# A change to a kernel

A Trainium2 kernel in raw Bass. Each change is traced through the code before it is run; then its result is given, and at the end why.

## The inputs

From the reference program:

~~~python
D_MODEL = 1024
BATCH = 1
SEQ = 512
DEPTH = 2
CHUNK = 64
N_MEM = 256
N_MIXERS = 4
EPS = 1e-6
ROPE_THETA = 10000.0
A_EXPAND = 128
A_HEADS = D_MODEL // A_EXPAND
A_KDIM = A_EXPAND
A_VDIM = D_MODEL // A_HEADS
A_WIDTH = A_HEADS * A_KDIM
B_KERNEL = 31
B_WIDTH = D_MODEL
C_HEAD_DIM = 64
C_Q_HEADS = D_MODEL // C_HEAD_DIM
C_GROUP = 8
C_KV_HEADS = C_Q_HEADS // C_GROUP
C_WINDOW = 128
C_WINDOW_CHUNKS = C_WINDOW // CHUNK
C_Q_WIDTH = C_Q_HEADS * C_HEAD_DIM
C_KV_WIDTH = C_KV_HEADS * C_HEAD_DIM
D_HEAD_DIM = 64
D_HEADS = D_MODEL // D_HEAD_DIM
D_WIDTH = D_HEADS * D_HEAD_DIM
D_QBLOCK = 128
X_HEADS = 4
X_HEAD_DIM = 128
X_WIDTH = X_HEADS * X_HEAD_DIM
MIX_WIDTH = D_MODEL
OUT_IN = MIX_WIDTH + X_WIDTH
A_IN = 4 * A_WIDTH + X_WIDTH
B_IN = 2 * B_WIDTH + X_WIDTH
C_IN = C_Q_WIDTH + 2 * C_KV_WIDTH + X_WIDTH
D_IN = 3 * D_WIDTH + D_HEADS + X_WIDTH
FFN_HIDDEN = -(-8 * D_MODEL // (3 * 256)) * 256
kernel_name = "hybrid_interleaved_streaming_trunk"
~~~

## The kernel

This version passes the check below. Parts that the changes do not touch are left out, as marked.

~~~python
from contextlib import ExitStack
import concourse.bass as bass
from concourse import mybir
F32 = mybir.dt.float32
F32R = mybir.dt.float32r
U32 = mybir.dt.uint32
ALU = mybir.AluOpType
ACT = mybir.ActivationFunctionType
AX_X = mybir.AxisListType.X
P = 128
EPS = 1e-6
CHUNK = 1024
def trunk(nc, x, mem, g_mix, g_ffn, w_out, w_kv, w_gu, w_down, g_mem, g_fin,
          a_w, a_b, a_lb, a_on, b_w, b_b, b_dw, b_dwb, b_lng, b_lnb, out):
    S, D = x.shape[1], x.shape[2]
    M = mem.shape[1]
    KT = D // P
    ST = S // P
    MT = M // P
    XH = 4
    XW = XH * P
    NH = D // P
# ... lines 23 to 34 left out
    rounds, pos = [], 0
    for r in range(KT):
# ... lines 37 to 42 stand in the diff
             ("mix1", pos), ("out1", MIXT), ("gu1", 2 * FT), ("down1", FT)]
    first, NCH = {}, 0
# ... lines 45 to 56 left out
    vec_rows, col, at = [], {}, 0
# ... lines 58 to 66 left out
    at = 0
# ... lines 68 to 81 left out
    with ExitStack() as ctx:
        where = [nc.sbuf_base + (-nc.sbuf_base) % 64]
        def place(name, shape, dt=F32, at=None):
            size = 4
            for n in shape[1:]:
                size *= n
            at = at and at + (-at) % 32
            if at is None:
                at = where[0]
                where[0] += size + (-size) % 32
            return nc.alloc_sbuf_tensor_at(name, shape, dt, offset=at)
        def sem(name):
# ... lines 94 to 99 stand in the diff
        hc = place("hc", [P, 2, 6])
        small = place("small", [P, 128])
        xT = place("xT", [P, KT, S])
        at_xg = where[0]
# ... lines 104 to 109 left out
        msq = place("msq", [P, S])
        sqsum = place("sqsum", [P, S])
        sq = place("sq", [P, 2, S])
        xgt = place("xgt", [P, 2, S])
        evt = place("evt", [P, 2, S])
        at_kv = where[0]
# ... lines 116 to 120 left out
        arena = where[0]
# ... lines 122 to 125 left out
        at_val = where[0]
        val = place("val", [P, ST, D])
        at_heads = where[0]
# ... lines 129 to 132 left out
        at_tail = where[0]
        tb = place("tb", [P, S])
        vh = place("vh", [P, 2, ST, P])
# ... lines 136 to 138 left out
        att = place("att", [P, ST, S], at=at_kv)
        vbias = place("vbias", [P, D], at=at_tail)
        xq = place("xq", [P, XH, S], at=at_heads)
        prob = place("prob", [P, ST, M], at=at_heads + 4 * XH * S)
        probT = place("probT", [P, MT, S], at=at_heads + 4 * XH * S + 4 * ST * M)
        memH = place("memH", [P, KT, M], F32R, at=arena)
        memL = place("memL", [P, KT, M], F32R, at=arena + 4 * KT * M)
        mrow = place("mrow", [P, MT, D], at=arena + 8 * KT * M)
        xrow = place("xrow", [P, ST, D], at=arena + 8 * KT * M + 4 * MT * D)
        vrow = place("vrow", [P, 4, P], at=arena + 8 * KT * M + 4 * MT * D + 4 * ST * D)
        msc = place("msc", [P, MT, D], at=at_val)
        y = place("y", [P, KT, S], at=at_val)
        PU = PAD + S + 2
        upad = place("upad", [P, PU], at=at_tail)
        upH = place("upH", [P, PU], F32R, at=at_tail + 4 * PU)
        upL = place("upL", [P, PU], F32R, at=at_tail + 8 * PU)
# ... lines 155 to 160 stand in the diff
        dgL = place("dgL", [P, 2, NTE, P], F32R, at=at_mixL + 8 * NTE * P)
        dwh = place("dwh", [P, TAPS * KT], F32R, at=at_tail + 12 * PU + 8 * S)
        dwl = place("dwl", [P, TAPS * KT])
        orow = place("orow", [P, ST, D], at=at_val)
        yT = place("yT", [P, KT, S], at=at_xg)
        assert max(where[0], arena + 8 * FT * S) <= nc.sbuf_usable_end, (where, nc.sbuf_usable_end)
        ps = ctx.enter_context(nc.psum_tensor("ps", [P, 8, 512], F32))
# ... lines 168 to 184 left out
        stat_done = sem("stat_done")
        ms_ready = sem("ms_ready")
# ... lines 187 to 192 stand in the diff
        hc_ready = sem("hc_ready")
        h_act = sem("h_act")
# ... lines 195 to 202 left out
        act_step, act_lo = sem("act_step"), sem("act_lo")
        c_sig, c_u, c_uhi, c_ulo, c_tap, c_y = (sem("c_sig"), sem("c_u"), sem("c_uhi"), sem("c_ulo"), sem("c_tap"),
# ... lines 205 to 215 stand in the diff
            return base + i * k, base // 2 + i * (k // 2), base % 2
        @block.sync
        def _(sp):
# ... lines 219 to 230 left out
            for c in range(2 * XH):
# ... lines 232 to 236 left out
                if n == 1:
                    for t in range(ST):
                        sp.dma_start(xrow[:, t, :], x[0, t * P:(t + 1) * P, :]).then_inc(s_x, 16)
                    sp.dma_start(vbias[:, :], a_b[0:1, 2 * D:3 * D].partition_broadcast(P)[:, 0, :]).then_inc(s_vb, 16)
            for layer in range(2):
                if layer == 0:
                    n = first["xq0"]
                    for c in range(XH):
                        fetch((n + c, c % 2), columns(a_w[0], 4 * D + c * P), P)
                    n = first["val"]
                    for c in range(2 * GT):
                        fetch((n + c, c % 2), rows(a_w[0], 2 * (c % GT), 2 * D + 512 * (c // GT)), 512)
# ... lines 249 to 285 left out
            sp.wait_ge(s_out, 16 * ST)
        @block.gpsimd
        def _(pool):
            step = [0]
            def link(ins):
                step[0] += 1
                ins.then_inc(s_pool, 1)
                pool.wait_ge(s_pool, step[0])
# ... lines 294 to 296 left out
            nc.gpsimd.memset(ones[:, :], 1.0).then_inc(s_const, 1)
            link(nc.gpsimd.memset(mask[:, :, :], 0.0))
            link(nc.gpsimd.tensor_copy(mask[:, 0, :], ident[:, :]))
            for lv in range(1, MASKED):
# ... lines 301 to 306 left out
                link(nc.gpsimd.affine_select(out=odd, in_=odd, compare_op=ALU.is_ge, fill=0.0, base=L - 1,
                                             pattern=[[2 * L, nb], [0, L]], channel_multiplier=-1))
            nc.gpsimd.memset(small[:, 127:128], 0.0).then_inc(s_const, 1)
            def sum_squares(norm, k0, k1):
                for k in range(max(k0, 1), k1):
# ... lines 312 to 314 left out
                    nc.gpsimd.tensor_tensor(sqsum[:, :], sqsum[:, :], sq[:, k % 2, :], ALU.add).then_inc(sq_sum, 1)
            def lo(base, i=0, k=0):
                num, half, par = at_chunk(base, i, k)
                pool.wait_ge(hi_ready, num + 1)
                nc.gpsimd.tensor_tensor(wL[:, par, :], raw[:, par, :], wH[:, par, :].bitcast(F32),
                                        ALU.subtract).then_inc(lo_ready, 1)
# ... lines 321 to 331 left out
            for m in range(0, KT, KT // 2):
                pool.wait_ge(m_hi, KT + m + KT // 2)
                nc.gpsimd.tensor_tensor(memL[:, m:m + KT // 2, :], memN[:, m:m + KT // 2, :],
                                        memH[:, m:m + KT // 2, :].bitcast(F32), ALU.subtract).then_inc(m_lo, KT // 2)
            nc.gpsimd.memset(upad[:, 0:PAD], 0.0)
            nc.gpsimd.memset(upad[:, PAD + S:PU], 0.0).then_inc(s_zero, 1)
            pool.wait_ge(lo_ready, first["mix1"] + 2)
            pool.wait_ge(c_dw, 1)
# ... lines 340 to 348 stand in the diff
                n = pe_taps[r]
                for dg, weights, at in ((dgH, cst, col["dw"]), (dgL, dwl, 0)):
                    w = weights[:, at:at + TAPS * KT].rearrange("p (t k) -> p t k", k=KT)[:, TAPS - n:, r:r + 1]
                    ins = nc.gpsimd.tensor_tensor(dg[:, r % 2, 0:n, :], ident[:, :].unsqueeze(1).broadcast_to([P, n, P]),
                                                  w.broadcast_to([P, n, P]), ALU.mult)
                ins.then_inc(c_diag, 1)
            diagonals(0)
# ... lines 356 to 367 stand in the diff
        def _(act):
            def hi(base, i=0, k=0):
# ... lines 370 to 375 left out
                nc.scalar.activation(wH[:, par, :], raw[:, par, :], ACT.Copy).then_inc(hi_ready, 1)
            def prep(norm, k):
                done = KT * norm + k
                if norm < 4:
                    act.wait_ge(xg_ready, done + 1)
                    nc.scalar.activation(xgH[:, k, :], xgt[:, k % 2, :], ACT.Copy).then_inc(xg_hi, 1)
# ... lines 382 to 386 left out
                elif k >= 3:
                    act.wait_ge(sq_sum, (KT - 1) * norm + k - 2)
                nc.scalar.activation(sqsum[:, :] if k == 0 else sq[:, k % 2, :], xT[:, k, :],
                                     ACT.Square).then_inc(sq_ready, 1)
            def root(norm):
                act.wait_ge(ms_ready, norm + 1)
                if norm in (0, 4):
                    ins = nc.scalar.activation(small[:, 68:68 + ST], small[:, 64:64 + ST], ACT.Sqrt)
# ... lines 395 to 397 left out
                nc.scalar.activation(rinv[:, :], msq[:, :], ACT.Sqrt).then_inc(r_ready, 1)
            def attn_exp(layer, h):
# ... lines 400 to 403 left out
                for t in range(ST):
                    ins = nc.scalar.activation(prob[:, t, :], ps[:, 6 + t // 2, (t % 2) * M:(t % 2 + 1) * M], ACT.Exp,
# ... lines 406 to 411 stand in the diff
                if a:
                    act.wait_ge(xo_done, a)
                nc.scalar.activation(probT[:, :, :], ps[:, 4:6, :], ACT.Copy).then_inc(pt_ready, 1)
            def attn_out(layer, h):
                a = XH * layer + h
                act.wait_ge(xo_done, a + 1)
                nc.scalar.activation(mixH[:, KT + h, :], ps[:, 4, :], ACT.Copy).then_inc(xo_hi, 1)
# ... lines 419 to 421 left out
            for t in range(MT):
                nc.scalar.activation(msc[:, t, :], mrow[:, t, :], ACT.Square,
                                     accum_out=small[:, t:t + 1]).then_inc(m_ss, 1)
# ... lines 425 to 427 left out
            nc.scalar.activation(small[:, 4:4 + MT], small[:, 2:2 + MT], ACT.Sqrt).then_inc(m_inv, 1)
            for k in range(KT):
                act.wait_ge(m_g, k + 1)
                nc.scalar.activation(memH[:, k, :], memN[:, k, :], ACT.Copy).then_inc(m_hi, 1)
            act.wait_ge(lbc, 3 + NLB)
            nc.scalar.activation(small[:, 16:16 + NLB * NH], small[:, 16:16 + NLB * NH], ACT.Exp).then_inc(lbe, 1)
# ... lines 434 to 436 left out
            for layer in range(2):
                if layer == 0:
# ... lines 439 to 453 left out
                    def head_out(h):
                        act.wait_ge(o_done, h + 1)
                        nc.scalar.activation(osq[:, :], ps[:, 4, :], ACT.Square).then_inc(o_sq, 1)
                        act.wait_ge(o_ms, h + 1)
                        nc.scalar.activation(oinv[:, :], oinv[:, :], ACT.Sqrt).then_inc(o_inv, 1)
# ... lines 459 to 478 left out
                else:
                    def query_bias(c):
# ... lines 481 to 486 stand in the diff
                            if kind == "gate" and r > XH:
                                attn_pt(1, r - XH - 1)
                                attn_out(1, r - XH - 1)
                            if kind == "K":
                                act.wait_ge(chunk_done, first["mix1"] + pos + 1)
                                nc.scalar.activation(KTs[1][:, c, :], ps[:, 6 + c % 2, 0:M], ACT.Copy).then_inc(e_free, 1)
                            if kind == "V" and c == XH - 1:
                                act.wait_ge(chunk_done, first["mix1"] + pos + 1)
                                nc.scalar.activation(VMs[1][:, :, :], ps[:, 4:4 + MT, :], ACT.Copy).then_inc(kv_done, 1)
                            if kind == "value":
# ... lines 497 to 502 left out
                                nc.scalar.activation(gate[:, :], evt[:, 0, :], ACT.Sigmoid, bias=cst[:, b:b + 1]).then_inc(c_sig, 1)
# ... lines 504 to 506 left out
                                    attn_exp(1, r - XH)
                                act.wait_ge(c_u, r + 1)
# ... lines 509 to 514 stand in the diff
                    if layer == 0 and c == 0:
                        head_out(NH - 2)
                    if layer == 0 and c == 3:
                        head_out(NH - 1)
# ... lines 519 to 534 stand in the diff
                            if k >= 2:
                                act.wait_ge(mix_lo, NH + k - 1)
                            nc.scalar.activation(evt[:, k % 2, :], xgt[:, k % 2, :], ACT.Silu,
                                                 scale=cst[:, col["lng"] + k:col["lng"] + k + 1],
                                                 bias=cst[:, col["lnb"] + k:col["lnb"] + k + 1]).then_inc(c_act, 1)
                            act.wait_ge(c_act, k + 2)
                            nc.scalar.activation(mixH[:, k, :], evt[:, k % 2, :], ACT.Copy).then_inc(mix_hi, 1)
                    for k in {NG - 1: (0, 1), NG: (2, 3), 2 * NG - 1: range(GT, KT)}.get(c, ()):
                        prep(2 * layer + 1, k)
                def ffn(b, i):
# ... lines 545 to 551 left out
                    nc.scalar.activation(xgt[:, 0, :], evt[:, 0, :], ACT.Silu).then_inc(silu_ready, 1)
# ... lines 553 to 575 left out
                if layer == 0:
                    for m in range(0, KT, KT // 2):
                        nc.scalar.activation(memH[:, m:m + KT // 2, :], memN[:, m:m + KT // 2, :],
                                             ACT.Copy).then_inc(m_hi, KT // 2)
            root(4)
            act.wait_ge(r_ready, 5)
            for t in range(ST):
                act.wait_ge(f_tr, KT)
                nc.scalar.activation(orow[:, t, GT * P:].rearrange("p (k c) -> p k c", c=P), ps[:, GT:KT, t * P:(t + 1) * P],
                                     ACT.Copy, scale=small[:, 68 + t:69 + t]).then_inc(f_row2, 1)
        @block.vector
        def _(dve):
            V = nc.vector
            own = [0]
            def link(ins):
                own[0] += 1
                ins.then_inc(lbc, 1)
                dve.wait_ge(lbc, own[0])
            def lo(base, i=0, k=0):
# ... lines 595 to 598 left out
                V.tensor_tensor(wL[:, par, :], raw[:, par, :], wH[:, par, :].bitcast(F32),
                                ALU.subtract).then_inc(lo_ready, 1)
            def gain(norm, k):
                done = KT * norm + k
                if norm == 4:
                    dve.wait_ge(x_upd, done + 1)
                    V.tensor_scalar(yT[:, k, :], xT[:, k, :], cst[:, col["fin"] + k:col["fin"] + k + 1], None,
                                    ALU.mult).then_inc(f_y, 1)
# ... lines 607 to 612 left out
                V.tensor_scalar(xgt[:, k % 2, :], xT[:, k, :], cst[:, col[name] + k:col[name] + k + 1], None,
                                ALU.mult).then_inc(xg_ready, 1)
            def gain_lo(norm, k):
# ... lines 616 to 618 left out
                V.tensor_tensor(xgL[:, k, :], xgt[:, k % 2, :], xgH[:, k, :].bitcast(F32),
                                ALU.subtract).then_inc(xg_lo, 1)
            def renew(norm, ks):
                for k in ks:
                    V.tensor_tensor(xT[:, k, :], ps[:, k, :], xT[:, k, :], ALU.add).then_inc(x_upd, 1)
# ... lines 624 to 627 left out
            def mean_square(norm):
                dve.wait_ge(stat_done, norm + 1)
                if norm in (0, 4):
                    link(V.tensor_scalar(small[:, 64:64 + ST], ps[:, 7 if norm else 3, 0:ST], 1.0 / D, EPS, ALU.mult, ALU.add))
                    ins = V.reciprocal(small[:, 64:64 + ST], small[:, 64:64 + ST])
# ... lines 633 to 635 left out
                link(V.tensor_scalar(msq[:, :], ps[:, 4 if norm == 2 else 2, :], 1.0 / D, EPS, ALU.mult, ALU.add))
                V.reciprocal(msq[:, :], msq[:, :]).then_inc(ms_ready, 1)
            def scaled(par):
                return V.tensor_tensor(evt[:, par, :], ps[:, par, :], rinv[:, :], ALU.mult)
            def attn_max(layer, h):
                a = XH * layer + h
                dve.wait_ge(sc_done, a + 1)
                link(V.reduce_max(small[:, 88:88 + ST], ps[:, 6:8, :].rearrange("p b (t m) -> p (b t) m", m=M), AX_X))
                V.tensor_scalar(small[:, 80:80 + ST], small[:, 88:88 + ST], -XSCALE, None,
                                ALU.mult).then_inc(mx_ready, 1)
# ... lines 646 to 651 stand in the diff
                                ALU.mult).then_inc(p_norm, 1)
            def attn_lo(layer, h):
                a = XH * layer + h
                dve.wait_ge(xo_hi, a + 1)
                V.tensor_tensor(mixL[:, KT + h, :], ps[:, 4, :], mixH[:, KT + h, :].bitcast(F32),
                                ALU.subtract).then_inc(xo_lo, 1)
            dve.wait_ge(m_ss, MT)
            link(V.tensor_scalar(small[:, 2:2 + MT], small[:, 0:MT], 1.0 / D, EPS, ALU.mult, ALU.add))
            V.reciprocal(small[:, 2:2 + MT], small[:, 2:2 + MT]).then_inc(m_ms, 1)
# ... lines 661 to 663 left out
            for t in range(MT):
                V.tensor_scalar(mrow[:, t, :], mrow[:, t, :], small[:, 4 + t:5 + t], None, ALU.mult).then_inc(m_row, 1)
# ... lines 666 to 668 left out
            for k in range(KT):
                dve.wait_ge(m_tr, k + 1)
                V.tensor_scalar(memN[:, k, :], ps[:, 4 + k % 4, 0:M], cst[:, col["mem"] + k:col["mem"] + k + 1],
                                None, ALU.mult).then_inc(m_g, 1)
                dve.wait_ge(m_hi, k + 1)
                V.tensor_tensor(memL[:, k, :], memN[:, k, :], memH[:, k, :].bitcast(F32),
                                ALU.subtract).then_inc(m_lo, 1)
            table = [cst[:, col[f"lb{r}"]:col[f"lb{r}"] + NH] for r in range(NLB)]
            shifted = small[:, 16:16 + NLB * NH].rearrange("p (r h) -> p r h", h=NH)
            top = small[:, 8:8 + NH]
            link(V.tensor_tensor(top, table[0], table[1], ALU.max))
            link(V.tensor_tensor(top, top, table[2], ALU.max))
            for r in range(NLB):
                link(V.tensor_tensor(shifted[:, r, :], table[r], top, ALU.subtract))
# ... lines 683 to 690 left out
            V.tensor_tensor(dwl[:, :], cst[:, col["dw"]:col["dw"] + TAPS * KT], dwh[:, :].bitcast(F32), ALU.subtract).then_inc(c_dw, 1)
# ... lines 692 to 703 left out
            for layer in range(2):
                if layer == 0:
# ... lines 706 to 717 left out
                    for h in range(XH):
# ... lines 719 to 723 left out
                        if c % GT == GT - 1:
                            dve.wait_ge(chunk_done, n + c + 1)
                            for t in range(ST):
                                V.scalar_tensor_tensor(out=val[:, t, 512 * (c // GT):512 * (c // GT + 1)], in0=ps[:, t, :],
                                                       scalar=small[:, 68 + t:69 + t],
                                                       in1=vbias[:, 512 * (c // GT):512 * (c // GT + 1)],
                                                       op0=ALU.mult, op1=ALU.add).then_inc(v_done, 1)
# ... lines 731 to 734 left out
                    def level(lv, h, q):
# ... lines 736 to 741 left out
                        if lv == 0:
                            V.tensor_tensor(A, A, fb[:, q, :], ALU.mult).then_inc(lv_ready, 1)
                        elif lv <= 8:
# ... lines 745 to 750 left out
                            ins = V.tensor_tensor(Be, Be, T[:, :, 1:2].broadcast_to([P, nb, L]), ALU.mult)
                            if lv <= 7:
                                ins = V.tensor_tensor(sums(lv), T[:, :, 0], T[:, :, 1], ALU.mult)
# ... lines 754 to 764 left out
                    def out_ms(h):
                        dve.wait_ge(o_stat, h + 1)
                        V.tensor_scalar(oinv[:, :], ps[:, 5, :], 1.0 / P, EPS, ALU.mult, ALU.add).then_inc(o_step, 1)
                        dve.wait_ge(o_step, 4 * h + 1)
                        V.reciprocal(oinv[:, :], oinv[:, :]).then_inc(o_ms, 1)
                    def out_split(h, q):
                        dve.wait_ge(o_inv, h + 1)
                        V.tensor_tensor(mixt[:, :], ps[:, 4, :], oinv[:, :], ALU.mult).then_inc(o_step, 1)
                        dve.wait_ge(o_step, 4 * h + 2)
                        V.scalar_tensor_tensor(out=mixt[:, :], in0=mixt[:, :], scalar=cst[:, col["a_on"]:col["a_on"] + 1],
                                               in1=gb[:, q, :], op0=ALU.mult, op1=ALU.mult).then_inc(o_step, 1)
                        dve.wait_ge(o_step, 4 * h + 3)
                        V.tensor_scalar(mixH[:, bass.ds(h, 1), :], mixt[:, :].unsqueeze(1), 1.0, None, ALU.mult).then_inc(o_step, 1)
                        dve.wait_ge(o_step, 4 * h + 4)
                        V.tensor_tensor(mixL[:, bass.ds(h, 1), :], mixt[:, :].unsqueeze(1),
                                        mixH[:, bass.ds(h, 1), :].bitcast(F32), ALU.subtract).then_inc(mix_lo, 1)
                    def head(b, i=0, k=0):
# ... lines 782 to 784 left out
                        V.tensor_scalar(hc[:, q, :].unsqueeze(2), headc[:, :, bass.ds(h, 1)], 1.0, None, ALU.mult).then_inc(hc_ready, 1)
                        if b == 0:
                            dve.wait_ge(xq_ready, XH)
                            dve.wait_ge(v_done, 2 * ST)
# ... lines 789 to 803 left out
                        V.tensor_scalar(vh[:, q, :, :], val[:, :, bass.ds(h * P, P)], 1.0, None, ALU.mult).then_inc(k_ready, 1)
                    def forget(h, q):
                        dve.wait_ge(hc_ready, h + 1)
                        dve.wait_ge(h_act, 3 * h + 1)
                        V.tensor_scalar(fb[:, q, :], fb[:, q, :], hc[:, q, 5:6], hc[:, q, 4:5], ALU.mult, ALU.add).then_inc(t_ready, 1)
                        dve.wait_ge(t_ready, h + 1)
                        V.tensor_scalar(kb[:, q, :], fb[:, q, :], -1.0, 1.0, ALU.mult, ALU.add)
# ... lines 811 to 815 left out
                else:
                    tapped = [0]
                    def taps(r, t0, t1):
                        for t in range(t0, t1):
                            w = cst[:, col["dw"] + t * KT + r:col["dw"] + t * KT + r + 1]
                            u = upad[:, t:t + S]
# ... lines 822 to 831 stand in the diff
                        dve.wait_ge(c_tap, tapped[0])
                        dve.wait_ge(c_pe, r + 1)
                        V.tensor_tensor(y[:, r, :], ps[:, tap_bank(r), :], y[:, r, :], ALU.add).then_inc(c_y, 1)
# ... lines 835 to 838 left out
                    for r in range(KT):
# ... lines 840 to 850 left out
                        if r > XH:
                            attn_lo(1, r - XH - 1)
# ... lines 853 to 859 stand in the diff
                        dve.wait_ge(c_u, r + 1)
# ... lines 861 to 874 stand in the diff
                                dve.wait_ge(chunk_done, first["mix1"] + pos + 1)
# ... lines 876 to 881 stand in the diff
                    if layer == 0 and c < 3:
                        for lv in range(4 * c, min(4 * c + 4, LV)):
# ... lines 884 to 891 left out
                    if c == 0:
                        dve.wait_ge(lo_ready, n + c + 2)
# ... lines 894 to 914 stand in the diff
                                                ALU.subtract).then_inc(mix_lo, 1)
                        if c == 2:
                            dve.wait_ge(mix_hi, KT)
                            V.tensor_tensor(mixL[:, KT - 1, :], evt[:, (KT - 1) % 2, :], mixH[:, KT - 1, :].bitcast(F32),
                                            ALU.subtract).then_inc(mix_lo, 1)
# ... lines 920 to 923 left out
                def ffn(b, i):
# ... lines 925 to 943 left out
                    V.tensor_tensor(xgt[:, 1, :], evt[:, 1, :], xgt[:, 0, :], ALU.mult).then_inc(act_step, 1)
                    dve.wait_ge(act_step, 2 * m + 1)
                    V.tensor_scalar(actH[:, bass.ds(j, 1), :], xgt[:, 1, :].unsqueeze(1), 1.0, None, ALU.mult).then_inc(act_step, 1)
                    dve.wait_ge(act_step, 2 * m + 2)
                    V.tensor_tensor(actL[:, bass.ds(j, 1), :], xgt[:, 1, :].unsqueeze(1), actH[:, bass.ds(j, 1), :].bitcast(F32),
                                    ALU.subtract).then_inc(act_lo, 1)
# ... lines 950 to 973 left out
            for t in range(ST):
                V.tensor_scalar(orow[:, t, 0:GT * P].rearrange("p (k c) -> p k c", c=P), ps[:, 0:GT, t * P:(t + 1) * P],
                                small[:, 68 + t:69 + t], None, ALU.mult).then_inc(f_row, 1)
        @block.tensor
        def _(pe):
            mm = nc.tensor.matmul
# ... lines 980 to 1013 left out
            def stat(norm):
# ... lines 1015 to 1021 left out
                mm(ps[:, 4 if norm == 2 else 2, :], ones[:, :], sqsum[:, :], start=True, stop=True).then_inc(stat_done, 1)
# ... lines 1023 to 1026 left out
            def attn_scores(layer, h):
                a = XH * layer + h
                pe.wait_ge(xq_ready, a + 1)
                if a:
                    pe.wait_ge(p_norm, a)
# ... lines 1032 to 1035 left out
            def attn_turn(layer, h):
                a = XH * layer + h
                pe.wait_ge(p_norm, a + 1)
# ... lines 1039 to 1050 left out
            def tile_taps(r):
                pe.wait_ge(c_diag, r + 1)
                pe.wait_ge(c_ulo, r + 1)
                if r >= 2:
                    pe.wait_ge(c_y, r - 1)
# ... lines 1056 to 1059 left out
                ins.then_inc(c_pe, 1)
# ... lines 1061 to 1087 left out
            for c in range(2 * XH):
# ... lines 1089 to 1092 left out
                if c == 0:
                    pe.wait_ge(s_x, 16 * ST)
# ... lines 1095 to 1100 left out
            for layer in range(2):
# ... lines 1102 to 1107 left out
                if layer == 0:
# ... lines 1109 to 1112 left out
                    for c in range(2 * GT):
# ... lines 1114 to 1117 left out
                        if c == GT:
                            pe.wait_ge(v_done, ST)
# ... lines 1120 to 1131 left out
                    pe.wait_ge(v_done, 2 * ST)
# ... lines 1133 to 1163 left out
                    def head_stat(h, first_head):
# ... lines 1165 to 1167 left out
                        mm(ps[:, 5, :], ones[:, :], osq[:, :], start=True, stop=True).then_inc(o_stat, 1)
# ... lines 1169 to 1185 left out
                else:
                    pe.wait_ge(tile_free, tile0["mix1"])
                    for r in range(KT):
                        for pos, kind, c in rounds[r]:
                            num = first["mix1"] + pos
                            if kind in ("gate", "value"):
                                bank = int(kind == "value")
                                tile_chunk(num, tile0["mix1"] + 2 * r + bank, bank=bank, ready=2 if num == first["mix1"] else None)
                                if pos == 0:
                                    stat(2)
# ... lines 1196 to 1201 stand in the diff
                                if c == 0:
                                    pe.wait_ge(ms_ready, 3)
                                memory_values(num, c)
                            else:
                                e = c if kind == "K" else XH + c
                                if e >= 2:
                                    pe.wait_ge(e_free, e - 1)
                                mem_in = (memH, memL) if kind == "K" else None
                                if kind == "K" and c == 0:
                                    pe.wait_ge(m_lo, 2 * KT)
                                tile_chunk(num, None, bank=6 + c % 2, other=mem_in, width=M if mem_in else S)
                        if r >= XH:
                            if r == XH:
# ... lines 1215 to 1220 stand in the diff
                pe.wait_ge(tile_free, tile0[f"gu{layer}"])
                for c, (g, kp) in enumerate(out_order[layer]):
                    if kp >= KT // 2 and (layer, c) != (1, 1):
                        pe.wait_ge(xo_lo, XH * layer + 2 * (kp - KT // 2) + 2)
                    elif kp < KT // 2:
# ... lines 1226 to 1230 left out
                        beside = lambda p: head_stat(NH - 1, False) if p == 0 else None
                    if layer == 1 and c == 1:
# ... lines 1233 to 1247 stand in the diff
                stat(2 * layer + 1)
                tile_chunk(n + 1, t0 + 1)
# ... lines 1250 to 1301 left out
~~~

## The check

Each version is built for the chip and then run in the instruction-level simulator with its race detector on. The run must end, and the outputs must be finite and agree with the reference within bounds. A version can fail by a data race, a semaphore race, a deadlock, NaN or inf, wrong values, a read of memory that it has not written, or a refusal by the build. The simulator fills memory that was never written with NaN and refuses most reads of bytes that still belong to an earlier tile. The race detector takes semaphore waits and drains, with what follows from them, as order. Queue order serves between TensorE's matmuls and transposes, except in the row-tile case below; on another engine it does not order a compute instruction's write after an earlier compute instruction's read, whatever the distance. It also counts as data races, when nothing orders them, two engines on one PSUM bank and 32-partition quadrant, reads included; two matmuls from different row tiles of one tiling mode into one bank and quadrant; and two Pool instructions in which different Q7 cores both read or both write the same 16 partitions, the cores being counted from each operand's start partition. A wait on an engine's compute instruction covers its earlier compute instructions. Most reads of SBUF or PSUM bytes last written under another tensor's name are refused, padding included.

## Change 1, to the kernel above

~~~diff
--- before.py
+++ after.py
@@ -37,6 +37,8 @@
         kinds = [("gate", r), ("value", r)] + extra[r]
         rounds.append([(pos + i, kind, c) for i, (kind, c) in enumerate(kinds)])
         pos += len(kinds)
+    MID = KT // 2
+    centre = [[]] * 5 + [[0, 1], [2, 3, 4], [5, 6]]
     pe_taps = [4, 3, 3, 3, 7, 8, 8, 8]
     sizes = [("kv0", 2 * XH), ("xq0", XH), ("val", 2 * GT), ("head", 3 * NH),
              ("out0", MIXT), ("gu0", 2 * FT), ("down0", FT),
@@ -94,6 +96,7 @@
             return ctx.enter_context(nc.semaphore(name))
         ident = place("ident", [P, P])
         ones = place("ones", [P, P])
+        at_mask = where[0]
         mask = place("mask", [P, MASKED, P])
         cst = place("cst", [P, NCOL])
         headc = place("headc", [P, 6, NH])
@@ -155,6 +158,10 @@
         gate = place("gate", [P, S], at=at_tail + 12 * PU)
         mu = place("mu", [P, S], at=at_tail + 12 * PU + 4 * S)
         NTE = max(pe_taps)
+        ysum = mu
+        y2 = place("y2", [P, S], at=at_mask)
+        rsd = place("rsd", [P, S], at=at_mask)
+        mid = place("mid", [P, S], at=at_mask + 4 * S)
         at_mixL = arena + 4 * MIXT * S
         assert 16 * NTE * P <= 4 * KT * S
         dgH = place("dgH", [P, 2, NTE, P], F32R, at=at_mixL)
@@ -187,6 +194,7 @@
         r_ready = sem("r_ready")
         xq_ready = sem("xq_ready")
         sc_done, mx_ready, p_exp, p_norm = sem("sc_done"), sem("mx_ready"), sem("p_exp"), sem("p_norm")
+        p_inv = sem("p_inv")
         pt_done, pt_ready, xo_done, xo_hi, xo_lo = (sem("pt_done"), sem("pt_ready"), sem("xo_done"),
                                                     sem("xo_hi"), sem("xo_lo"))
         v_done = sem("v_done")
@@ -205,11 +213,16 @@
                                                 sem("c_y"))
         c_dw, c_diag, c_pe = sem("c_dw"), sem("c_diag"), sem("c_pe")
         e_free = sem("e_free")
-        c_pool, c_mu, c_cent, c_sq, c_var, c_act, c_norm = (sem("c_pool"), sem("c_mu"), sem("c_cent"), sem("c_sq"),
-                                                            sem("c_var"), sem("c_act"), sem("c_norm"))
+        c_sum = sem("c_sum")
+        c_mid_pe, c_mid = sem("c_mid_pe"), sem("c_mid")
+        c_cent, c_sq, c_sqs = sem("c_cent"), sem("c_sq"), sem("c_sqs")
+        c_mu, c_var, c_less = sem("c_mu"), sem("c_var"), sem("c_less")
+        c_act, c_norm = sem("c_act"), sem("c_norm")
         f_y, f_tr, f_row, f_row2, s_out = sem("f_y"), sem("f_tr"), sem("f_row"), sem("f_row2"), sem("s_out")
         block = ctx.enter_context(nc.Block())
         HEADS_LOOP = (NH - 2) // 2
+        def square_slot(k):
+            return (sq if k % 4 < 2 else xgt)[:, k % 2, :]
         def tap_bank(r):
             return 7 if r == KT - 1 else 2 + r % 2
         def at_chunk(base, i=0, k=0):
@@ -340,9 +353,19 @@
             def sum_tile(k):
                 pool.wait_ge(c_y, k + 1)
                 if k > 1:
-                    pool.wait_ge(c_pool, k - 1)
-                nc.gpsimd.tensor_tensor(mu[:, :], (y[:, 0, :] if k == 1 else mu[:, :]), y[:, k, :],
-                                        ALU.add).then_inc(c_pool, 1)
+                    pool.wait_ge(c_sum, k - 1)
+                nc.gpsimd.tensor_tensor(ysum[:, :], (y[:, 0, :] if k == 1 else ysum[:, :]), y[:, k, :],
+                                        ALU.add).then_inc(c_sum, 1)
+            def centre_tile(k):
+                pool.wait_ge(c_mid, 1)
+                pool.wait_ge(c_sum, k)
+                nc.gpsimd.tensor_tensor(y[:, k, :], y[:, k, :], mid[:, :], ALU.subtract).then_inc(c_cent, 1)
+            def square_sum(k):
+                pool.wait_ge(c_sq, k + 1)
+                if k > 1:
+                    pool.wait_ge(c_sqs, k - 1)
+                nc.gpsimd.tensor_tensor(sqsum[:, :], (square_slot(0) if k == 1 else sqsum[:, :]), square_slot(k),
+                                        ALU.add).then_inc(c_sqs, 1)
             def diagonals(r):
                 if r >= 2:
                     pool.wait_ge(c_pe, r - 1)
@@ -356,12 +379,27 @@
             for r in range(KT):
                 for pos, kind, c in rounds[r]:
                     lo(first["mix1"] + pos + 2)
-                    if kind == "gate" and r < KT - 1:
-                        diagonals(r + 1)
-                if r >= 3:
-                    sum_tile(r - 2)
-            sum_tile(KT - 2)
-            sum_tile(KT - 1)
+                    if kind == "gate":
+                        for k in (centre[r - 1] if r else []):
+                            if k:
+                                square_sum(k)
+                        if r == KT - 1:
+                            centre_tile(centre[r][0])
+                        else:
+                            for k in centre[r]:
+                                centre_tile(k)
+                            diagonals(r + 1)
+                        if r >= 2:
+                            sum_tile(r - 1)
+                        if r == KT - 1:
+                            for k in centre[r][1:]:
+                                centre_tile(k)
+                pool.wait_ge(c_uhi, r + 1)
+                if r:
+                    pool.wait_ge(c_pe, r)
+                nc.gpsimd.tensor_tensor(upL[:, :], upad[:, :], upH[:, :].bitcast(F32), ALU.subtract).then_inc(c_ulo, 1)
+            for k in centre[KT - 1]:
+                square_sum(k)
             sum_squares(3, 0, KT)
             sum_squares(4, 0, KT)
         @block.scalar
@@ -406,6 +444,11 @@
                                                bias=small[:, 80 + t:81 + t], scale=XSCALE,
                                                accum_out=small[:, 84 + t:85 + t])
                 ins.then_inc(p_exp, 1)
+                if layer:
+                    act.wait_ge(p_inv, h + 1)
+                    for t in range(ST):
+                        ins = nc.scalar.activation(prob[:, t, :], prob[:, t, :], ACT.Copy, scale=small[:, 92 + t:93 + t])
+                    ins.then_inc(p_norm, 1)
             def attn_pt(layer, h):
                 a = XH * layer + h
                 act.wait_ge(pt_done, a + 1)
@@ -481,6 +524,11 @@
                         act.wait_ge(e_free, XH + c + 1)
                         b = col["b_b"] + 2 * KT + c
                         nc.scalar.activation(xq[:, c, :], xgt[:, c % 2, :], ACT.Identity, bias=cst[:, b:b + 1]).then_inc(xq_ready, 1)
+                    def square(k):
+                        act.wait_ge(c_cent, k + 1)
+                        if k >= 4:
+                            act.wait_ge(c_sqs, max(k - 4, 1))
+                        nc.scalar.activation(square_slot(k), y[:, k, :], ACT.Square).then_inc(c_sq, 1)
                     for r in range(KT):
                         for pos, kind, c in rounds[r]:
                             hi(first["mix1"] + pos + 2)
@@ -509,6 +557,11 @@
                                 if r:
                                     act.wait_ge(c_pe, r)
                                 nc.scalar.activation(upH[:, :], upad[:, :], ACT.Copy).then_inc(c_uhi, 1)
+                                if r == XH:
+                                    act.wait_ge(c_mid_pe, 1)
+                                    nc.scalar.activation(mid[:, :], ps[:, 5, :], ACT.Copy, scale=1.0 / (MID * P)).then_inc(c_mid, 1)
+                                for k in centre[r]:
+                                    square(k)
                 n = first[f"out{layer}"]
                 NG = MIXT // 2
                 for c in range(2 * NG):
@@ -519,16 +572,11 @@
                     hi(n + c + 2)
                     if layer == 1 and c == 0:
                         attn_pt(1, XH - 1)
+                        square(KT - 1)
                         attn_out(1, XH - 1)
                     if layer == 1 and c == 1:
-                        for k in range(KT):
-                            act.wait_ge(c_cent, k + 1)
-                            if k >= 2:
-                                act.wait_ge(c_sq, k)
-                                act.wait_ge(c_var, k - 1)
-                            nc.scalar.activation(sq[:, k % 2, :], y[:, k, :], ACT.Square).then_inc(c_sq, 1)
                         act.wait_ge(c_norm, 1)
-                        nc.scalar.activation(mu[:, :], msq[:, :], ACT.Sqrt).then_inc(c_act, 1)
+                        nc.scalar.activation(rsd[:, :], msq[:, :], ACT.Sqrt).then_inc(c_act, 1)
                     if layer == 1 and 1 <= c <= 3:
                         for k in {1: range(0, 6), 2: range(6, 8), 3: range(0)}[c]:
                             act.wait_ge(c_norm, k + 2)
@@ -646,6 +694,9 @@
             def attn_norm(layer, h):
                 a = XH * layer + h
                 dve.wait_ge(p_exp, a + 1)
+                if layer:
+                    V.reciprocal(small[:, 92:92 + ST], small[:, 84:84 + ST]).then_inc(p_inv, 1)
+                    return
                 link(V.reciprocal(small[:, 92:92 + ST], small[:, 84:84 + ST]))
                 V.tensor_tensor(prob[:, :, :], prob[:, :, :],
                                 small[:, 92:92 + ST].unsqueeze(2).broadcast_to([P, ST, M]),
@@ -822,10 +873,12 @@
                             if t == 0:
                                 b = col["dwb"] + r
                                 ins = V.tensor_scalar(y[:, r, :], u, w, cst[:, b:b + 1], ALU.mult, ALU.add)
+                            elif t == 1:
+                                ins = V.tensor_scalar(y2[:, :], u, w, None, ALU.mult)
                             else:
-                                dve.wait_ge(c_tap, tapped[0])
-                                ins = V.scalar_tensor_tensor(out=y[:, r, :], in0=u, scalar=w, in1=y[:, r, :],
-                                                             op0=ALU.mult, op1=ALU.add)
+                                dve.wait_ge(c_tap, tapped[0] - 1)
+                                to = y2[:, :] if t % 2 else y[:, r, :]
+                                ins = V.scalar_tensor_tensor(out=to, in0=u, scalar=w, in1=to, op0=ALU.mult, op1=ALU.add)
                             ins.then_inc(c_tap, 1)
                             tapped[0] += 1
                     def add_taps(r):
@@ -853,7 +906,7 @@
                         dve.wait_ge(c_sig, r + 1)
                         dve.wait_ge(tile_free, tile0["mix1"] + 2 * r + 2)
                         if r:
-                            dve.wait_ge(c_uhi, r)
+                            dve.wait_ge(c_ulo, r)
                         b = col["b_b"] + r
                         V.scalar_tensor_tensor(out=upad[:, PAD:PAD + S], in0=evt[:, 1, :], scalar=cst[:, b:b + 1],
                                                in1=gate[:, :], op0=ALU.add, op1=ALU.mult).then_inc(c_u, 1)
@@ -861,14 +914,13 @@
                         taps(r, 0, 2)
                         if r >= XH:
                             attn_max(1, r - XH)
-                        dve.wait_ge(c_uhi, r + 1)
-                        if r:
-                            dve.wait_ge(c_pe, r)
-                        V.tensor_tensor(upL[:, :], upad[:, :], upH[:, :].bitcast(F32), ALU.subtract).then_inc(c_ulo, 1)
                         taps(r, 2, last // 2)
                         if r >= XH:
                             attn_norm(1, r - XH)
                         taps(r, last // 2, last)
+                        dve.wait_ge(c_tap, tapped[0])
+                        V.tensor_tensor(y[:, r, :], y[:, r, :], y2[:, :], ALU.add).then_inc(c_tap, 1)
+                        tapped[0] += 1
                         for pos, kind, c in rounds[r]:
                             if kind == "q":
                                 dve.wait_ge(e_free, XH + c)
@@ -876,6 +928,8 @@
                                 if c >= 2:
                                     dve.wait_ge(xq_ready, XH + c - 1)
                                 V.tensor_tensor(xgt[:, c % 2, :], ps[:, 6 + c % 2, :], rinv[:, :], ALU.mult).then_inc(e_free, 1)
+                def less(k):
+                    V.tensor_tensor(y[:, k, :], y[:, k, :], mu[:, :], ALU.subtract).then_inc(c_less, 1)
                 n = first[f"out{layer}"]
                 NG = MIXT // 2
                 for c in range(2 * NG):
@@ -894,21 +948,36 @@
                     lo(n + c + 2)
                     if layer == 1 and c == 0:
                         add_taps(KT - 1)
+                        dve.wait_ge(c_y, KT)
+                        dve.wait_ge(c_sum, KT - 2)
+                        V.tensor_tensor(ysum[:, :], ysum[:, :], y[:, KT - 1, :], ALU.add).then_inc(c_sum, 1)
+                        dve.wait_ge(c_sum, KT - 1)
+                        V.tensor_tensor(y[:, KT - 1, :], y[:, KT - 1, :], mid[:, :], ALU.subtract).then_inc(c_cent, 1)
+                        dve.wait_ge(c_sq, KT)
+                        dve.wait_ge(c_sqs, KT - 2)
+                        V.tensor_tensor(sqsum[:, :], sqsum[:, :], square_slot(KT - 1), ALU.add).then_inc(c_sqs, 1)
                         attn_lo(1, XH - 1)
+                        dve.wait_ge(c_mu, 1)
+                        link(V.scalar_tensor_tensor(out=mu[:, :], in0=ps[:, 6, :], scalar=1.0 / D, in1=mid[:, :],
+                                                    op0=ALU.mult, op1=ALU.subtract))
+                        link(V.tensor_tensor(msq[:, :], mu[:, :], mu[:, :], ALU.mult))
+                        dve.wait_ge(c_var, 1)
+                        link(V.scalar_tensor_tensor(out=msq[:, :], in0=ps[:, 7, :], scalar=1.0 / D, in1=msq[:, :],
+                                                    op0=ALU.mult, op1=ALU.subtract))
+                        link(V.tensor_scalar(msq[:, :], msq[:, :], 0.0, EPS, ALU.max, ALU.add))
+                        V.reciprocal(msq[:, :], msq[:, :]).then_inc(c_norm, 1)
+                        for k in range(3):
+                            less(k)
                     if layer == 1 and c == 1:
-                        dve.wait_ge(c_mu, 1)
-                        link(V.tensor_scalar(mu[:, :], ps[:, 4, :], 1.0 / D, None, ALU.mult))
-                        for k in range(KT):
-                            V.tensor_tensor(y[:, k, :], y[:, k, :], mu[:, :], ALU.subtract).then_inc(c_cent, 1)
-                        dve.wait_ge(c_var, KT)
-                        link(V.tensor_scalar(msq[:, :], ps[:, 5, :], 1.0 / D, EPS, ALU.mult, ALU.add))
-                        V.reciprocal(msq[:, :], msq[:, :]).then_inc(c_norm, 1)
                         dve.wait_ge(c_act, 1)
                     if layer == 1 and 1 <= c <= 2:
                         for k in {1: range(0, 6), 2: range(6, 8)}[c]:
                             if k >= 2:
                                 dve.wait_ge(c_act, k)
-                            V.tensor_tensor(xgt[:, k % 2, :], y[:, k, :], mu[:, :], ALU.mult).then_inc(c_norm, 1)
+                            dve.wait_ge(c_less, k + 1)
+                            V.tensor_tensor(xgt[:, k % 2, :], y[:, k, :], rsd[:, :], ALU.mult).then_inc(c_norm, 1)
+                            if k + 3 < KT:
+                                less(k + 3)
                             if k >= 1:
                                 dve.wait_ge(mix_hi, k)
                                 V.tensor_tensor(mixL[:, k - 1, :], evt[:, (k - 1) % 2, :], mixH[:, k - 1, :].bitcast(F32),
@@ -1196,6 +1265,8 @@
                                 if kind == "gate" and r:
                                     tile_taps(r - 1)
                                 if kind == "gate" and r > XH:
+                                    if r == XH + 1:
+                                        pe.wait_ge(c_mid, 1)
                                     attn_turn(1, r - XH - 1)
                                     attn_values(1, r - XH - 1)
                             elif kind == "V":
@@ -1215,6 +1286,9 @@
                                 pe.wait_ge(kv_done, 2)
                                 pe.wait_ge(e_free, 2 * XH)
                             attn_scores(1, r - XH)
+                        if r == XH:
+                            pe.wait_ge(c_sum, MID - 1)
+                            mm(ps[:, 5, :], ones[:, :], ysum[:, :], start=True, stop=True).then_inc(c_mid_pe, 1)
                     pe.wait_ge(c_y, KT - 1)
                 n = first[f"out{layer}"]
                 NG = MIXT // 2
@@ -1233,15 +1307,14 @@
                         tile_taps(KT - 1)
                         attn_turn(1, XH - 1)
                         attn_values(1, XH - 1)
+                        pe.wait_ge(c_sum, KT - 1)
+                        mm(ps[:, 6, :], ones[:, :], ysum[:, :], start=True, stop=True).then_inc(c_mu, 1)
+                        pe.wait_ge(c_y, KT)
+                        pe.wait_ge(c_sqs, KT - 1)
+                        mm(ps[:, 7, :], ones[:, :], sqsum[:, :], start=True, stop=True).then_inc(c_var, 1)
                         pe.wait_ge(xo_lo, 2 * XH)
                     group_chunk(n + c, GT * g, lambda kk: (mixH[:, 2 * kp + kk, :], mixL[:, 2 * kp + kk, :]),
                                 c % NG == 0, c % NG == NG - 1, between=beside)
-                    if layer == 1 and c == 1:
-                        pe.wait_ge(c_pool, KT - 1)
-                        mm(ps[:, 4, :], ones[:, :], mu[:, :], start=True, stop=True).then_inc(c_mu, 1)
-                        for k in range(KT):
-                            pe.wait_ge(c_sq, k + 1)
-                            mm(ps[:, 5, :], ones[:, :], sq[:, k % 2, :], start=(k == 0), stop=(k == KT - 1)).then_inc(c_var, 1)
                 n = first[f"gu{layer}"]
                 t0 = tile0[f"gu{layer}"]
                 tile_chunk(n, t0, ready=2 * layer + 1)
~~~

### Trace

1. The hunks, in order.
- `MID`, `centre`: MID=4; centre tiles 0,1 at r=5, 2–4 at r=6, 5,6 at r=7.
- `at_mask`: the address of `mask`.
- `ysum = mu`; `y2` and `rsd` at `at_mask`, `mid` at `at_mask + 4*S`.
- Semaphores: `p_inv` and new `c_sum`, `c_mid_pe`, `c_mid`, `c_sqs`, `c_less`; `c_pool` goes.
- `square_slot`: sq0, sq1, xgt0, xgt1 in rotation.
- Pool: `sum_tile`, `centre_tile`, `square_sum`, and the upL subtraction, which moves here.
- ACT: prob scaling in layer 1, `square`, `mid`, `rsd`.
- DVE: `attn_norm` stops at the reciprocal; taps in two chains (y, y2); the LayerNorm tail at c==0; `less`.
- PE: a wait on `c_mid`, a matmul into bank 5, then banks 6 and 7 at c==1.

2. Space. `y2`, `rsd` and `mid` need 2*4*512 = 4096 bytes over `mask`, which has MASKED*512. MASKED's definition is left out; the masks over 128 rows are `ident` plus block lengths, which suits 8 (4096 exactly), but the line is not printed. Nothing new enlarges `where[0]`. In the printed code `mask` serves the layer 0 levels only. Names: `y2` is written by tap 1 before tap 3 reads it; `mid` by ACT before its reads; `rsd` by Sqrt before DVE reads it, after `y2`'s last read.

3. Taps on DVE. At t=2 the count is base+2 and the wait is `tapped[0] - 1` = base+1, so t=0 has landed; at t=3 the wait is base+2, so t=1 has landed. For r=0 there are 27 taps, for r=7 23; the pattern holds. Then `dve.wait_ge(c_tap, tapped[0])` precedes `y + y2`, which itself counts. Can tap 1 of the next r overwrite `y2` while that add reads it? `add_taps` waits `c_tap` at the full count. Its call is in lines 840 to 850: the rest of the loop is printed, and Pool's `sum_tile(r - 1)` needs its `c_y`. It therefore precedes `taps(r, 0, 2)`, and the question closes.

4. upL on Pool. It waits `c_uhi` r+1 and `c_pe` r, so PE has finished with the former upL. DVE's next upad write now waits `c_ulo` r, which implies ACT's read (Pool waited `c_uhi`) and Pool's read. DVE's own tap reads are covered by the `c_tap` wait. tile_taps(r) waits `c_ulo` r+1. Closed.

5. Does moving it create a cycle? Pool at gate r: sum_tile(r-1) waits `c_y` r, from add_taps(r-1), from `c_pe` r, from tile_taps(r-1) after gate chunk r. That chunk's low part was made two positions earlier, and `c_ulo` r came at the end of round r-1. The value chunk of r also had its low part at the last position of r-1. No cycle.

6. Attention. DVE no longer waits `c_uhi` between attn_max and attn_norm, which matters because ACT now waits `p_inv` inside attn_exp, ahead of its upH. DVE goes c_u, taps, attn_max, taps, `p_exp`, reciprocal with `p_inv`; nothing there needs upH. ACT's scaling reads its own Exp output: `p_inv` follows DVE's wait on `p_exp`, so those writes have landed. `small[92:96]` is next written after the next `p_exp`, which covers ACT's earlier reads; `small[84:88]` is rewritten after `p_inv`. `p_norm` gets 4 from DVE in layer 0, then 4 from ACT. Copy with an AP scale also stands in the `orow` lines.

7. mid. PE at the end of r=4 waits `c_sum` 3 (tiles 0..3 summed) and writes bank 5. Bank 5's VMs read is closed by `kv_done, 2` at r==XH. ACT reads it, then `c_mid`; PE waits `c_mid` before attn_turn(1,0) turns into banks 4 and 5. May sum_tile(4) overwrite ysum while PE reads? At r=5 Pool runs centre_tile(0) first, with `c_mid` 1. Closed. The scale 1/512 is the mean of four tiles.

8. Centring in place. Tile k must already be summed. Tiles 0–3: `c_mid` implies `c_sum` 3, tile 0 included. Tile 4 at r=6 waits 4 (made at r=5), 5 at r=7 waits 5, and 6 waits 6 after sum_tile(6). Good.

9. Square slots. square(4) and (5) wait `c_sqs` 1, which read slots 0 and 1; square(6) waits 2; square(7) waits 3. Each is the reader of the slot. Pool's square_sum(1) at r=6 needs `c_sq` 2 from ACT round 5; 2..4 at r=7 need 5 from round 6; 5,6 need 7 from round 7. xgt was read by query_bias on ACT: later ACT increments reach Pool, and `c_cent` returns, so the reads have completed before square(2).

10. Semaphore race on `c_cent`: the eighth increment is DVE's, the others Pool's. Can DVE's come before centre_tile(6)? DVE's `c_sum` 6 alone does not cover it, since sum_tile(6) precedes centre_tile(6). But `dve.wait_ge(lo_ready, n + c + 2)` at c==0 asks for Pool's last `lo`, on r=7's last kind, after centre_tile(6) in Pool's order. A wait covers earlier ones. Closed. `c_sum` 7 and `c_sqs` 7 follow DVE waits for 6.

11. out1. PE does its part at c==1: tile_taps(7) into bank 7, attn_turn, attn_values, `c_sum` 7, bank 6, then `c_y` 8 and `c_sqs` 7, bank 7. Bank 7 against exp(1,3): `c_ulo` 8 implies upH of r=7, after attn_exp on ACT. Bank 7 against add_taps(7): `c_y` 8 closes it. The Trainium skill's PSUM page makes any two engines in one bank and quadrant a collision, so these waits are what is needed.
DVE at c==0: add_taps(7), sum, centre, wait `c_sq` 8, square sum, attn_lo, `c_mu`, `c_var`. ACT: attn_pt, square(7) (`c_cent` 8), attn_out. PE passes attn_values before it needs `c_sum` 7, so attn_out gets `xo_done`; DVE's `c_sq` comes before attn_lo. PE's chunk n+1 needs only Pool's low part and `xo_lo` 8. No cycle.

12. Arithmetic. mu = mean − mid; msq = E[(y−mid)²] − mu², floored at 0, plus EPS; `less` gives y − mean. mu is overwritten after `c_mu`, when PE has read ysum. Each chained DVE step goes through `link`. `less` on k needs ACT's square read: `c_sq` 8 was waited for. c==0 does 0..2, c==1 adds 3..7; each product waits `c_less` k+1. xgt's Pool reads are covered by `c_sqs` 6 and the DVE one by `c_var`.

13. Afterwards: prep(3,·) writes sqsum and sq on ACT after `c_norm`, which follows `c_var` and so PE's read. Banks 4–7 are taken by group 1 at c≥6, after DVE's reads through `mix_lo`.

14. Forecast: no fault found. The riskiest new access is DVE's increment of `c_cent` beside Pool's, closed by the `lo_ready` wait at c==0. The remaining uncertainty is MASKED and the unseen lines.

Verdict before the run: it passes the check (chance of passing: 85 in 100).

### Result

The version passed the check.

## Why change 1 passed

A near version deadlocked:

~~~text
DeadlockException: Deadlock detected!
simulate(): machine quiescent with 42 timeline(s) still parked — deadlock:
  core 0 I-1438: parked on SemWait { wait: SyncWait { sync_type: semaphore, id: 101, ant_name: Some("landed1"), wait_mode: sem_ge_imm, wait_value: Some(1024), wait_reg: None }, receive_overhead_ns: 4 }
  core 0 I-2965: parked on SemWait { wait: SyncWait { sync_type: semaphore, id: 104, ant_name: Some("chunk_done"), wait_mode: sem_ge_imm, wait_value: Some(128), wait_reg: None }, receive_overhead_ns: 7 }
[cut]
~~~

From that version to this one:

~~~diff
--- before.py
+++ after.py
@@ -381,5 +381,5 @@
                     lo(first["mix1"] + pos + 2)
                     if kind == "gate":
-                        for k in centre[r - 1]:
+                        for k in (centre[r - 1] if r else []):
                             if k:
                                 square_sum(k)
@@ -395,9 +395,8 @@
                             for k in centre[r][1:]:
                                 centre_tile(k)
-                    if kind == "value":
-                        pool.wait_ge(c_uhi, r + 1)
-                        if r:
-                            pool.wait_ge(c_pe, r)
-                        nc.gpsimd.tensor_tensor(upL[:, :], upad[:, :], upH[:, :].bitcast(F32), ALU.subtract).then_inc(c_ulo, 1)
+                pool.wait_ge(c_uhi, r + 1)
+                if r:
+                    pool.wait_ge(c_pe, r)
+                nc.gpsimd.tensor_tensor(upL[:, :], upad[:, :], upH[:, :].bitcast(F32), ALU.subtract).then_inc(c_ulo, 1)
             for k in centre[KT - 1]:
                 square_sum(k)
~~~

The easiest place to break is Pool's first round. `centre = [[]] * 5 + [[0, 1], [2, 3, 4], [5, 6]]`, so at r=0 the plain index `centre[r - 1]` is `centre[-1]`, which Python takes as `[5, 6]`. The near version had that line. Its Pool would call `square_sum(5)` in the first gate round and stop at `pool.wait_ge(c_sq, k + 1)`, that is 6. ACT calls `square` only from r=5 on, and no engine gets there without Pool's later low parts. The passing line is `for k in (centre[r - 1] if r else []):`.

The message fits. By `at_chunk`, `landed1` at 1024 = 16*64 means odd chunk 127. With 122 chunks before `mix1` (inferred, since some sizes are left out), Pool at pos 0 has made the low part of 124 and blocks before 125. Chunk 127 shares its `raw` slot with 125, so it likely cannot be fetched, and ACT's `hi` likely parks on it. Had Pool stopped first at the value branch's `c_uhi` wait, the low part of 125 would already be made. The message does not name the cause, and the second wait (`chunk_done` 128) is not tied to a line here.

The two versions also differ in where upL is formed, in the value branch or after the round. That change alone is not run. The rule comes from the code: a list index of -1, then a wait whose increments lie downstream.

The trace in hindsight. The result follows from steps 4 to 11 together, with step 5 on the moved upL and step 10 on `c_cent` closing real risks. Step 9 traced `square_sum` at r=6, r=7 and after the loop, but the trace did not test the guard at r=0, where the near version stops. It therefore missed the most fragile line, although its verdict holds.

Step 2 rested on a left-out line: MASKED = 8 was a guess. Step 3 placed the `add_taps` call by inference in left-out lines. The pass settles for the simulator that these layouts and orders serve; it settles nothing about the chip.

To carry over. When a software-pipelined loop reads the previous round's entry of a Python list, evaluate the index at round 0: -1 silently picks the last entry and can make an in-order engine wait for work that lies rounds ahead.
